# A change to a kernel

A Trainium2 kernel in raw Bass. Each change is traced through the code before it is run; then its result is given, and at the end why.

## The inputs

From the reference program:

~~~python
D_MODEL = 1024
BATCH = 1
SEQ = 512
DEPTH = 1
CHUNK = 64
Q_BLOCK = 128
FOX_HEADS = 8
FOX_HEAD_DIM = 64
FOX_WIDTH = FOX_HEADS * FOX_HEAD_DIM
GLA_HEADS = 4
GLA_KEY_DIM = 128
GLA_VAL_DIM = 256
GLA_QK_WIDTH = GLA_HEADS * GLA_KEY_DIM
GLA_V_WIDTH = GLA_HEADS * GLA_VAL_DIM
GLA_GATE_RANK = 16
GLA_GATE_TEMP = 16.0
GLA_NORM_EPS = 1e-5
PEER_HEADS = 8
PEER_N_KEYS = 128
PEER_N_EXPERTS = PEER_N_KEYS * PEER_N_KEYS
PEER_QUERY_DIM = 256
PEER_HALF = PEER_QUERY_DIM // 2
PEER_TOPK = 16
PEER_TOKEN_BLOCK = 128
ALPHA = (2.0 * DEPTH) ** 0.25
BETA = (8.0 * DEPTH) ** -0.25
LN_EPS = 1e-5
IN_SPLIT_SIZES = (FOX_WIDTH, FOX_WIDTH, FOX_WIDTH, FOX_HEADS,
                  GLA_QK_WIDTH, GLA_QK_WIDTH, GLA_V_WIDTH, GLA_V_WIDTH, GLA_GATE_RANK,
                  D_MODEL, D_MODEL)
IN_WIDTH = sum(IN_SPLIT_SIZES)
IN_SPLIT_POINTS = tuple(int(v) for v in np.cumsum(IN_SPLIT_SIZES)[:-1])
kernel_name = "hybrid_fox_gla_peer_block"
_drawn_inputs = setup_inputs
def setup_inputs(seed: int = 0) -> dict:
    key = jax.random.key(seed)
    ks = jax.random.split(key, 17)
    f32 = jnp.float32
    nrm = lambda k, shape: jax.random.normal(k, shape, f32)
    L = DEPTH
    return {
        "x": nrm(ks[0], (BATCH, SEQ, D_MODEL)),
        "w_in": nrm(ks[1], (L, D_MODEL, IN_WIDTH)) * D_MODEL ** -0.5,
        "fox_f_bias": 3.0 + 0.5 * nrm(ks[2], (L, FOX_HEADS)),
        "gla_gate_up": nrm(ks[3], (L, GLA_GATE_RANK, GLA_QK_WIDTH)) * GLA_GATE_RANK ** -0.5,
        "gla_gate_bias": 0.1 * nrm(ks[4], (L, GLA_QK_WIDTH)),
        "gla_norm_gain": 1.0 + 0.02 * nrm(ks[5], (L, GLA_HEADS, GLA_VAL_DIM)),
        "w_out_fox": nrm(ks[6], (L, FOX_WIDTH, D_MODEL)) * FOX_WIDTH ** -0.5,
        "w_out_gla": nrm(ks[7], (L, GLA_V_WIDTH, D_MODEL)) * GLA_V_WIDTH ** -0.5,
        "w_out": nrm(ks[8], (L, D_MODEL, D_MODEL)) * (D_MODEL ** -0.5 * BETA),
        "ln1_gain": 1.0 + 0.02 * nrm(ks[9], (L, D_MODEL)),
        "ln1_bias": 0.02 * nrm(ks[10], (L, D_MODEL)),
        "peer_w_query": nrm(ks[11], (L, D_MODEL, PEER_HEADS, PEER_QUERY_DIM)) * D_MODEL ** -0.5,
        "peer_sub_keys": nrm(ks[12], (L, PEER_HEADS, 2, PEER_N_KEYS, PEER_HALF)) * PEER_HALF ** -0.5,
        "peer_expert_u": nrm(ks[13], (L, PEER_N_EXPERTS, D_MODEL)) * D_MODEL ** -0.5,
        "peer_expert_v": nrm(ks[14], (L, PEER_N_EXPERTS, D_MODEL)) * BETA,
        "ln2_gain": 1.0 + 0.02 * nrm(ks[15], (L, D_MODEL)),
        "ln2_bias": 0.02 * nrm(ks[16], (L, D_MODEL)),
    }
def setup_inputs(seed=0):
    import zlib
    import numpy as np
    out = dict(_drawn_inputs(seed))
    spreads = {}
    factors = {'gla_norm_gain': 3.729, 'ln2_gain': 2.862, 'ln2_bias': 2.858}
    for name, (base, spread) in spreads.items():
        noise = np.random.default_rng([zlib.crc32(name.encode()), seed]).standard_normal(out[name].shape)
        drawn = base * np.exp(spread * noise) if base else spread * noise
        out[name] = __import__('jax').numpy.asarray(drawn.astype(out[name].dtype))
    for name, factor in factors.items():
        out[name] = (out[name] * factor).astype(out[name].dtype)
    return out
~~~

## The kernel

This version passes the check below. Parts that the changes do not touch are left out, as marked.

~~~python
from contextlib import ExitStack
import concourse.bass as bass
from concourse import mybir
ALU = mybir.AluOpType
ACT = mybir.ActivationFunctionType
AX = mybir.AxisListType
F32 = mybir.dt.float32
F32R = mybir.dt.float32r
BF16 = mybir.dt.bfloat16
U32 = mybir.dt.uint32
P = 128
D = 1024
S = 512
KC = D // P
TB = S // P
# ... lines 16 to 22 left out
PH = 8
NKEY = 128
TOPK = 16
HP = 2 * PH
# ... lines 27 to 30 left out
QW = 1024
RING = 8
STAGE = 4
UNIT = 4
NUNIT = NKEY // UNIT
KIB = 1024
NPICK = PH * TOPK
ND = S - P
GB = 32
GT = 4
NGB = ND // GB
# ... lines 42 to 85 stand in the diff
        def at(name, shape, dt, kib):
            return nc.alloc_sbuf_tensor_at(name, shape, dt, offset=origin + int(kib * KIB))
        stage = at("stage", [P, STAGE, QW], F32, 0)
        w_hi = at("w_hi", [P, RING, QW], F32R, 16)
        w_lo = at("w_lo", [P, RING, QW], F32R, 48)
        x_hi = at("x_hi", [P, KC, S], F32R, 80)
        x_lo = at("x_lo", [P, KC, S], F32R, 96)
        Q = 112
        small_sb = at("small_sb", [P, KC, SMALL], F32, Q + 0)
        glrT = at("glrT", [GRANK + 1, S], F32, Q + 1.5)
        gate_up_sb = at("gate_up_sb", [GRANK + 1, GH * GK], F32, Q + 3.5)
        xT_raw = at("xT_raw", [P, KC, S], F32, Q + 48)
        f_hi = at("f_hi", [P, 4, S], F32R, Q + 0)
        f_lo = at("f_lo", [P, 4, S], F32R, Q + 8)
        fqT = at("fqT", [P, 4, S], F32, Q + 16)
        fkT = at("fkT", [P, 4, S], F32, Q + 24)
# ... lines 102 to 115 left out
        x1 = at("x1", [P, TB, D], F32, Q + 0)
        acc0 = at("acc0", [P, D], F32, Q + 16)
# ... lines 118 to 121 left out
        score = [at(f"score{t}", [P, HP, NKEY], F32, q) for t, q in enumerate((Q + 60, Q + 20, Q + 28, Q + 36))]
        cand = at("cand", [P, PH, TOPK * TOPK], F32, Q + 68)
        pick_keys = at("pick_keys", [P, 2, ND], BF16, Q + 76)
        gate_parts = at("gate_parts", [P, 3, ND], BF16, Q + 77.5)
        gat = at("gat", [P, GATHER, D], F32, Q + 44)
# ... lines 127 to 137 left out
        E = Q + 80
# ... lines 139 to 141 left out
        later = at("later", [P, P], F32, E + 1)
        iota_n = at("iota_n", [P, NKEY], F32, E + 1.5)
        tiny = at("tiny", [P, 256], F32, E + 2)
        head_sel_raw = at("head_sel_raw", [FH, FH, P], F32, Q + 8)
        head_sel = at("head_sel", [FH, FH, P], F32R, E + 3)
        cum_hi = at("cum_hi", [FH, S], F32R, Q + 6)
        cum_lo = at("cum_lo", [FH, S], F32R, Q + 14)
        gla_gain_sb = at("gla_gain_sb", [P, D], F32, E + 3)
        cum = at("cum", [FH, S], F32, E + 7)
        logf = at("logf", [FH, S], F32, E + 9)
        logf2 = at("logf2", [FH, S], F32, E + 11)
        zero_row = at("zero_row", [FH, S], F32, Q + 72)
        tmp = at("tmp", [P, 2, S], F32, E + 9)
        pT = at("pT", [P, 2, S], F32, E + 9)
        top_v = at("top_v", [P, HP, TOPK], F32, E + 3)
        top_i = at("top_i", [P, HP, TOPK], U32, E + 4)
        top_if = at("top_if", [P, HP, TOPK], F32, E + 5)
        best = at("best", [P, PH, TOPK], F32, E + 6)
        pos = at("pos", [P, PH, TOPK], U32, E + 6.5)
# ... lines 161 to 170 stand in the diff
        etot = tiny[:, 80:112].rearrange("p (h c) -> p h c", h=GH)
        negmax = tiny[:, 112:144]
        psums = tiny[:, 144:176]
        recips = tiny[:, 176:208]
        chunk_ind = tiny[:, 208:210]
        eps_col = tiny[:, 210:211]
        mv = tiny[:, 212:220].rearrange("p (t s) -> p t s", t=TB)
# ... lines 178 to 183 stand in the diff
        fox_bank = [bank[0], bank[1], bank[2], bank[7]]
        def sem(name):
            return ctx.enter_context(nc.semaphore(name))
        landed = [sem(f"landed{i}") for i in range(STAGE)]
        hi_done, split_done, quarter_used = sem("hi_done"), sem("split_done"), sem("quarter_used")
        const_made, pool_step = sem("const_made"), sem("pool_step")
        xt_in = [sem(f"xt_in{i}") for i in range(4)]
        small_in, gate_up_in, bias_in, gla_gain_in, gain_in = sem("small_in"), sem("gate_up_in"), sem("bias_in"), sem("gla_gain_in"), sem("gain_in")
        xt_hi, xt_split = sem("xt_hi"), sem("xt_split")
        sel_ready = sem("sel_ready")
        small_done, glr_ready, ff_ready, cum_ready = sem("small_done"), sem("glr_ready"), sem("ff_ready"), sem("cum_ready")
        aux_done, proj_evac = sem("aux_done"), sem("proj_evac")
        la_ready, kdec_ready = sem("la_ready"), sem("kdec_ready")
        fox_logits, fox_max, fox_exp, fox_norm = sem("fox_logits"), sem("fox_max"), sem("fox_exp"), sem("fox_norm")
        fox_turned, fox_pT, fox_pv, fox_hi, fox_split = sem("fox_turned"), sem("fox_pT"), sem("fox_pv"), sem("fox_hi"), sem("fox_split")
        kv_done, state_done, o_read, o_evac = sem("kv_done"), sem("state_done"), sem("o_read"), sem("o_evac")
        rms_sqrt, silu_ready, o_gated = sem("rms_sqrt"), sem("silu_ready"), sem("o_gated")
        wout_done = sem("wout_done")
        oT_done, oT_hi, oT_split = sem("oT_done"), sem("oT_hi"), sem("oT_split")
        sig_ready, merged, m_hi_done, m_split = sem("sig_ready"), sem("merged"), sem("m_hi_done"), sem("m_split")
        x_in, ln_var, ln_sqrt, x1_ready, acc_ready = sem("x_in"), sem("ln_var"), sem("ln_sqrt"), sem("x1_ready"), sem("acc_ready")
        x1T_done, x1T_hi, x1T_split = sem("x1T_done"), sem("x1T_hi"), sem("x1T_split")
        q_evac, keys_in = sem("q_evac"), sem("keys_in")
        sc_done, sc_evac = sem("sc_done"), sem("sc_evac")
# ... lines 208 to 214 stand in the diff
        gates_in = [sem("gates_in_a"), sem("gates_in_b")]
        act_in = [sem("act_in_a"), sem("act_in_b")]
        gelu_done, wt_mul, wt_hi_done, wt_done = sem("gelu_done"), sem("wt_mul"), sem("wt_hi_done"), sem("wt_done")
        ffn_done = sem("ffn_done")
        ln2_in, ln2_var, ln2_sqrt, y_ready, y_out = sem("ln2_in"), sem("ln2_var"), sem("ln2_sqrt"), sem("y_ready"), sem("y_out")
        act_step, dve_step = sem("act_step"), sem("dve_step")
        n_proj = 9 * 4
        first_merge = n_proj
        first_wout = first_merge + 4 * KC
# ... lines 224 to 231 stand in the diff
        def wait_product(eng, name, r):
            if name in AUX:
                eng.wait_ge(aux_done, 4 * AUX.index(name) + r + 1)
# ... lines 235 to 246 stand in the diff
            load_x(0)
            load_x(1)
            m = 0
            for n in range(first_expert):
# ... lines 251 to 258 left out
            for k in range(NKEY):
                load(first_expert + k, expert_uT[k])
            for k in range(NKEY):
                load(first_value + k, expert_v[k])
            for t in range(TB):
                sp.wait_ge(y_ready, t + 1)
                sp.dma_start(out[t * P:(t + 1) * P, :], acc0[:] if t == 0 else x1[:, t, :]).then_inc(y_out, 16)
            sp.wait_ge(y_out, 16 * TB)
        @block.gpsimd
        def _(pool):
            steps = [0]
            def step(ins):
                steps[0] += 1
                ins.then_inc(pool_step, 1)
                pool.wait_ge(pool_step, steps[0])
# ... lines 274 to 281 left out
            step(nc.gpsimd.affine_select(out=ident[:], in_=ident[:], compare_op=ALU.not_equal, fill=1.0, base=0,
                                         pattern=[[-1, P]], channel_multiplier=1))
            step(nc.gpsimd.affine_select(out=ident_b[:], in_=ident_b[:], compare_op=ALU.not_equal, fill=1.0, base=0,
                                         pattern=[[-1, P]], channel_multiplier=1))
            step(nc.gpsimd.affine_select(out=mask_b[:], in_=mask_b[:], compare_op=ALU.is_ge, fill=NEG, base=0,
                                         pattern=[[-1, P]], channel_multiplier=1))
            step(nc.gpsimd.affine_select(out=later[:], in_=later[:], compare_op=ALU.is_ge, fill=0.0, base=-1,
                                         pattern=[[-1, P]], channel_multiplier=1))
            step(nc.gpsimd.memset(later[CHUNK:P, 0:CHUNK], 0.0))
            step(nc.gpsimd.memset(chunk_ind[0:CHUNK, 0:1], 1.0))
# ... lines 292 to 324 stand in the diff
            def mm3(dst, l_hi, l_lo, r_hi, r_lo, first, last):
                mm(dst, l_lo, r_hi, start=first, stop=False)
                mm(dst, l_hi, r_lo, start=False, stop=False)
                return mm(dst, l_hi, r_hi, start=False, stop=last)
            quarter = [0]
            def columns(dst, a_hi, a_lo, kc=KC):
                n = quarter[0]
                pe.wait_ge(split_done, n + 1)
                s = n % RING
                for k in range(kc):
                    c = slice(k * P, (k + 1) * P)
                    ins = mm3(dst, w_hi[:, s, c], w_lo[:, s, c], a_hi[:, k, :], a_lo[:, k, :], k == 0, k == kc - 1)
                quarter[0] += 1
                return ins.then_inc(quarter_used, 1)
            def rows(dsts, a_hi, a_lo):
                for q in range(4):
                    n = quarter[0]
                    pe.wait_ge(split_done, n + 1)
                    s = n % RING
# ... lines 344 to 477 left out
            for t in range(TB):
                r = slice(t * P, (t + 1) * P)
                for half in range(2):
                    for k in range(KC):
                        n = first_wout + 4 * half + k // 2
                        if t == 0:
                            pe.wait_ge(split_done, n + 1)
# ... lines 485 to 497 left out
            for c in range(HP):
                if c >= 4:
                    pe.wait_ge(q_evac, c - 3)
                columns(bank[4 + c % 4][:], x_hi, x_lo)
            pe.wait_ge(q_evac, HP)
            pe.wait_ge(keys_in, 16)
            def key_scores(t):
                for g in range(4):
# ... lines 506 to 508 left out
                        hp = 4 * g + j
                        ins = mm(bank[4 + g][:, j * P:(j + 1) * P], qT[:, t, hp, :], keys[:, hp, :],
                                 start=True, stop=True)
                    ins.then_inc(sc_done, 1)
# ... lines 513 to 524 stand in the diff
                pe.wait_ge(picks_ready, t)
                if t >= 2:
                    pe.wait_ge(picks_evac, t - 1)
# ... lines 528 to 544 left out
            for tile in range(NKEY):
                if tile in TURN_AT:
                    turn_picks(TURN_AT[tile])
                score_tile(tile)
                for g in range(groups_by(tile - 1), groups_by(tile)):
                    gate_group(g)
            def value_part(v, b, half):
                n = first_value + v
                s, w = n % RING, v % WT
                r, c = slice((b - 1) * P, b * P), slice(half * 512, half * 512 + 512)
                return mm3(bank[2 * b + half][:], wt_hi[:, w, r], wt_lo[:, w, r], w_hi[:, s, c], w_lo[:, s, c],
                           v == 0, v == NKEY - 1)
# ... lines 557 to 569 stand in the diff
                    for v in range(NKEY - TAIL_TILES, NKEY):
                        ins = value_part(v, b, half)
                    ins.then_inc(ffn_done, 1)
        @block.scalar
        def _(sc):
            act_f = nc.scalar.activation
            steps = [0]
            def step(ins):
                steps[0] += 1
                ins.then_inc(act_step, 1)
                sc.wait_ge(act_step, steps[0])
            next_hi = [0]
            def round_quarter(n, slot, width, land, free):
                sc.wait_ge(landed[slot % STAGE], land)
                if free is not None:
                    sc.wait_ge(quarter_used, free)
                act_f(w_hi[:, slot, 0:width], stage[:, slot % STAGE, 0:width], ACT.Copy).then_inc(hi_done, 1)
# ... lines 587 to 596 left out
            for k in range(KC):
# ... lines 598 to 601 left out
                act_f(x_hi[:, k, :], xT_raw[:, k, :], ACT.Copy).then_inc(xt_hi, 1)
# ... lines 603 to 655 left out
            for i in range(NS + 5):
                if i < NS:
# ... lines 658 to 661 left out
                    act_f(probs[:, i % 4, 0:w], fox_bank[i % 4][:, 0:w], ACT.Exp, bias=negmax[:, i:i + 1],
                          accum_out=psums[:, i:i + 1]).then_inc(fox_exp, 1)
# ... lines 664 to 675 left out
            for t in range(TB):
# ... lines 677 to 679 left out
                for half in range(2):
                    b = bank[4 + 2 * (t % 2) + half]
                    act_f(o[:, t, half * 512:half * 512 + 512], b[:], ACT.Copy)
                    for j in range(2):
                        ins = act_f(tmp[:, half, j * GV:(j + 1) * GV], b[:, j * GV:(j + 1) * GV], ACT.Square,
                                    accum_out=ss[:, 4 * t + 2 * half + j:4 * t + 2 * half + j + 1])
# ... lines 686 to 715 left out
            sc.dma_start(x1[:], x.rearrange("(t p) d -> p t d", p=P)).then_inc(x_in, 16)
            ahead(first_wout + 7)
            round_merged(KC - 1)
            sc.dma_start(keys[:], keysT).then_inc(keys_in, 16)
            sc.wait_ge(m_split, KC)
            sc.dma_start(ln_g1[:], ln1_gain.broadcast_to([P, D])).then_inc(gain_in, 16)
            sc.dma_start(ln_b1[:], ln1_bias.broadcast_to([P, D])).then_inc(gain_in, 16)
# ... lines 723 to 734 left out
            for c in range(HP):
# ... lines 736 to 738 left out
                if c == 0:
                    act_f(acc0[:], x1[:, 0, :], ACT.Copy, scale=ALPHA).then_inc(acc_ready, 1)
            for t in range(TB):
                for g in range(4):
                    sc.wait_ge(sc_done, 4 * t + g + 1)
                    act_f(score[t][:, 4 * g:4 * g + 4, :],
# ... lines 745 to 748 left out
            def evac_picks(t):
                r = slice((t - 1) * P, t * P)
                sc.wait_ge(picks_turned, t)
                act_f(pick_keys[:, :, r], bank[2][:, 0:2 * P].rearrange("p (a t) -> p a t", a=2), ACT.Copy)
                act_f(gate_parts[:, 0, r], bank[2][:, 2 * P:3 * P], ACT.Copy).then_inc(picks_evac, 1)
            def gelu_tile(t):
# ... lines 755 to 764 stand in the diff
                if j == 0 and b >= 2:
                    sc.wait_ge(gm_written[b % 2], 16 * (b // 2))
                act_f(gstage[b % 2][:, :, GT * j:GT * j + GT],
                      bank[4 + g % 4][:].rearrange("p (t i) -> p i t", t=GT), ACT.Copy).then_inc(gm_evac, 1)
                if j == GB // GT - 1:
                    sc.wait_ge(gm_evac, g + 1)
                    sc.dma_start(gate_dram[:, :, b, :].rearrange("u p c -> p u c"),
                                 gstage[b % 2][:, :, :].rearrange("p (u c) t -> p u (c t)", c=UNIT)).then_inc(gm_written[b % 2], 16)
            def load_unit(u):
                for parity in range(2):
# ... lines 775 to 782 stand in the diff
                    sc.wait_ge(quarter_used, first_value + v - WT + 1)
                act_f(wt_hi[:, v % WT, :], act[:, v // UNIT % 2, v % UNIT, :], ACT.Copy).then_inc(wt_hi_done, 1)
            last_group_tile = FIRST_GATE + GATE_SPAN - 1
            for t in range(NKEY):
                if t in EXP_AT:
                    exp_gates(EXP_AT[t])
                if t in TURN_AT:
                    evac_picks(TURN_AT[t])
                gelu_tile(t)
                ahead(first_expert + t + 4)
                store_tile(t)
                for g in range(groups_by(t - 1), groups_by(t)):
# ... lines 795 to 800 left out
                if t == NKEY - 2:
# ... lines 802 to 805 left out
            for v in range(1, NKEY):
                round_weight(v)
                if v + 3 < NKEY:
                    ahead(first_value + v + 3)
# ... lines 810 to 820 stand in the diff
                    normalize(0)
            for t in range(1, TB):
                normalize(t)
        @block.vector
        def _(dve):
            v = nc.vector
            steps = [0]
            def step(ins):
                steps[0] += 1
                ins.then_inc(dve_step, 1)
                dve.wait_ge(dve_step, steps[0])
            for k in range(KC):
                dve.wait_ge(xt_hi, k + 1)
                v.tensor_tensor(x_lo[:, k, :], xT_raw[:, k, :], x_hi[:, k, :], ALU.subtract).then_inc(xt_split, 1)
            step(v.memset(zero_row[:], 0.0))
            dve.wait_ge(ff_ready, 1)
            step(v.scalar_tensor_tensor(out=logf[:], in0=logf[:], scalar=0.0, in1=logf2[:], op0=ALU.min, op1=ALU.subtract))
            step(v.tensor_tensor_scan(cum[:], logf[:], zero_row[:], 0.0, ALU.add, ALU.add))
            step(v.tensor_copy(cum_hi[:], cum[:]))
            v.tensor_tensor(cum_lo[:], cum[:], cum_hi[:], ALU.subtract).then_inc(cum_ready, 1)
            for r in range(TB):
                dve.wait_ge(proj_evac, 8 + r + 1)
                v.scalar_tensor_tensor(out=la[:, r, :], in0=la[:, r, :], scalar=0.0, in1=tmp[:, r % 2, :],
                                       op0=ALU.min, op1=ALU.subtract).then_inc(la_ready, 1)
            for r in range(TB):
                dve.wait_ge(proj_evac, 20 + r + 1)
                v.tensor_tensor(kdec[:, r, :], kdec[:, r, :], tmp[:, r % 2, :], ALU.mult).then_inc(kdec_ready, 1)
            NS = FH * TB
            for i in range(NS + 5):
# ... lines 850 to 853 left out
                if 1 <= i < NS + 1:
# ... lines 855 to 858 left out
                    v.tensor_scalar(probs[:, s % 4, 0:w], probs[:, s % 4, 0:w], recips[:, s:s + 1], None,
                                    ALU.mult).then_inc(fox_norm, 1)
                if i >= 5 and (i - 5) % 8 == 7:
                    c = (i - 5) // 8
                    dve.wait_ge(fox_hi, c + 1)
                    v.tensor_tensor(f_lo[:, c, :], bank[5 + c % 2][:], f_hi[:, c, :], ALU.subtract).then_inc(fox_split, 1)
            for c in range(NCH):
                for h in range(GH):
# ... lines 867 to 871 left out
                    else:
                        dve.wait_ge(state_done, 4 * (c - 1) + h + 1)
                        v.scalar_tensor_tensor(out=state[:, c % 2, h, :], in0=state[:, 1 - c % 2, h, :],
                                               scalar=etot[:, h, c:c + 1], in1=bank[h][:, 0:GV],
                                               op0=ALU.mult, op1=ALU.add).then_inc(state_done, 1)
# ... lines 877 to 885 left out
            for r in range(8):
# ... lines 887 to 889 left out
                v.tensor_tensor(o[:, t, c], o[:, t, c], tmp[:, r % 2, :], ALU.mult).then_inc(o_gated, 1)
            for k in range(KC):
                dve.wait_ge(oT_hi, k + 1)
                v.tensor_tensor(o_lo[:, k, :], bank[k][:], o_hi[:, k, :], ALU.subtract).then_inc(oT_split, 1)
            def split_merged(d):
                dve.wait_ge(m_hi_done, d + 1)
                v.tensor_tensor(m_lo_parts[d // 4][:, d % 4, :], sig_b[:, d % 2, :], m_hi[:, d, :],
                                ALU.subtract).then_inc(m_split, 1)
            for d in range(KC):
# ... lines 899 to 903 left out
                v.tensor_tensor(sig_b[:, d % 2, :], sig_a[:, d % 2, :], sig_b[:, d % 2, :], ALU.add).then_inc(merged, 1)
# ... lines 905 to 912 left out
            def norm_apply(src, t, gain, bias, var, sqrt, done):
# ... lines 914 to 918 left out
                v.scalar_tensor_tensor(out=src, in0=src, scalar=sd[:, t:t + 1], in1=bias[:],
                                       op0=ALU.mult, op1=ALU.add).then_inc(done, 1)
            def split_x1(t):
                for half in range(2):
                    dve.wait_ge(x1T_hi, 2 * t + half + 1)
                    k = slice(4 * half, 4 * half + 4)
                    v.tensor_tensor(x_lo[:, k, t * P:(t + 1) * P], bank[2 * t + half][:].rearrange("p (k t) -> p k t", k=4),
                                    x_hi[:, k, t * P:(t + 1) * P], ALU.subtract).then_inc(x1T_split, 1)
            dve.wait_ge(x_in, 16)
            dve.wait_ge(gain_in, 32)
            for t in range(TB):
                for half in range(2):
# ... lines 931 to 934 left out
                    c = slice(half * 512, half * 512 + 512)
                    ins = v.scalar_tensor_tensor(out=x1[:, t, c], in0=x1[:, t, c], scalar=ALPHA, in1=bank[2 * t + half][:],
                                                 op0=ALU.mult, op1=ALU.add)
                step(ins)
                norm_stats(x1[:, t, :], t).then_inc(ln_var, 1)
                norm_apply(x1[:, t, :], t, ln_g1, ln_b1, ln_var, ln_sqrt, x1_ready)
                if t >= 1:
                    split_x1(t - 1)
# ... lines 943 to 999 stand in the diff
                ti = top_if[:].rearrange("p (h s) k -> p h s k", s=2)
                eq = cand[:].rearrange("p h (k o) -> p h k o", o=TOPK)
# ... lines 1002 to 1014 stand in the diff
                gx = ijg[:, t % 2, 2, :].rearrange("p (h k) -> p h k", h=PH)
                step(v.tensor_reduce(gsum, gx, AX.X, ALU.add))
                step(v.reciprocal(grec, gsum))
                share = grec.unsqueeze(2).broadcast_to(heads)
                if t == 0:
                    step(v.tensor_tensor(g0.rearrange("p (h k) -> p h k", h=PH), gx, share, ALU.mult))
                else:
                    v.tensor_tensor(gx, gx, share, ALU.mult).then_inc(picks_ready, 1)
            def split_gates(t):
                r = slice((t - 1) * P, t * P)
                dve.wait_ge(picks_evac, t)
# ... lines 1026 to 1054 stand in the diff
            keys_of = iota_g[:].unsqueeze(1).broadcast_to(pairs)
            def by_pair(values):
                return values.rearrange("p (b t) -> p b t", t=2).unsqueeze(2).broadcast_to(pairs)
            def one_hots(g):
                tok = slice(GT * g, GT * g + GT)
# ... lines 1060 to 1064 left out
                for part in range(3):
                    ins = v.tensor_tensor(oh_gate[:, g % 2, part], oh_i[:, g % 2],
                                          by_pair(gate_parts[:, part, tok]), ALU.mult)
                ins.then_inc(oh_ready, 1)
            for g in range(NGROUP):
# ... lines 1070 to 1077 stand in the diff
                    dve.wait_ge(gates_in[u % 2], 16 * (u // 2 + 1))
                    dve.wait_ge(act_in[u % 2], 16 * (u // 2 + 1))
                a = act[:, u % 2, k, :].rearrange("p (b t) -> p b t", b=NGB)
                v.tensor_tensor(a, a, gates[:, u % 2, :, k, :], ALU.mult).then_inc(wt_mul, 1)
            def weight_low(w):
# ... lines 1083 to 1105 stand in the diff
                    norm_apply(acc0[:], 0, ln_g2, ln_b2, ln2_var, ln2_sqrt, y_ready)
            for t in range(1, TB):
                for half in range(2):
                    c = slice(half * 512, half * 512 + 512)
                    dve.wait_ge(ffn_done, 2 * (t - 1) + half + 1)
                    ins = v.scalar_tensor_tensor(out=x1[:, t, c], in0=x1[:, t, c], scalar=ALPHA, in1=bank[2 * t + half][:],
                                                 op0=ALU.mult, op1=ALU.add)
                step(ins)
                norm_stats(x1[:, t, :], t).then_inc(ln2_var, 1)
                norm_apply(x1[:, t, :], t, ln_g2, ln_b2, ln2_var, ln2_sqrt, y_ready)
def kernel(**inputs):
# ... lines 1117 to 1119 left out
    def of(name):
        return np.ascontiguousarray(inputs[name])[0]
    x = of("x")
    w_in = of("w_in")
    widths = [512, 512, 512, FH, GH * GK, GH * GK, D, D, GRANK, D, D]
    at = [sum(widths[:i]) for i in range(len(widths))]
# ... lines 1126 to 1129 left out
    def rows(w, half, q):
# ... lines 1131 to 1134 left out
    quarters += [rows(w, half, q) for w in (gv, gg) for half in range(2) for q in range(4)]
    w_gla, w_fox, w_out = of("w_out_gla"), of("w_out_fox"), of("w_out")
    for d in range(D // P):
        quarters += [columns(mga, d), columns(mgb, d), columns(w_gla, d)]
    quarters += [rows(w_out, half, q) for half in range(2) for q in range(4)]
    w_query = of("peer_w_query").reshape(D, HP * P)
    quarters += [columns(w_query, c) for c in range(HP)]
    arrays = {
        "xT": x.reshape(S, KC, P).transpose(2, 1, 0),
        "x": x.reshape(S, D),
        "mix_stream": np.stack(quarters),
        "fox_stream": np.stack([columns(w_fox, d) for d in range(D // P)]),
        "small_w": np.concatenate([ff, ff, ff, ff, glr], axis=1).reshape(KC, P, SMALL).transpose(1, 0, 2),
        "fox_f_bias": of("fox_f_bias")[None],
        "gate_up": of("gla_gate_up"),
        "gate_bias": of("gla_gate_bias")[None],
        "gla_gain": of("gla_norm_gain").reshape(1, D),
        "ln1_gain": of("ln1_gain")[None], "ln1_bias": of("ln1_bias")[None],
# ... lines 1153 to 1159 stand in the diff
    nc = bacc.Bacc("TRN2", target_bir_lowering=False, num_devices=1)
    args = {k: nc.dram_tensor(f"in_{k}", a.shape, mybir.dt.from_np(a.dtype), kind="ExternalInput").ap()
            for k, a in arrays.items()}
    out = nc.dram_tensor("out_0", (S, D), F32, kind="ExternalOutput").ap()
    build(nc, out=out, **args)
    r = run_bass_kernel_spmd(nc, [{f"in_{k}": a for k, a in arrays.items()}], core_ids=[0])
    return r.results[0]["out_0"].reshape(1, S, D)
~~~

## The check

Each version is built for the chip and then run in the instruction-level simulator with its race detector on. The run must end, and the outputs must be finite and agree with the reference within bounds. A version can fail by a data race, a semaphore race, a deadlock, NaN or inf, wrong values, a read of memory that it has not written, or a refusal by the build. The simulator fills memory that was never written with NaN and refuses most reads of bytes that still belong to an earlier tile.

## Change 1, to the kernel above

~~~diff
--- before.py
+++ after.py
@@ -42,44 +42,25 @@
 NGROUP = ND // GT
 WT = 5
 GATHER = 4
-TOPK0_END = 12.5
-TOPK_SPAN = 19.6
-TOPK_TICKS = 16
-EXP_AT = {14: 0, 31: 1, 50: 2, 68: 3}
-TURN_AT = {43: 1, 62: 2, 74: 3}
-FIRST_GATE = 75
-GATE_SPAN = 46
-TAIL_TICKS = NPICK - 3 * TOPK_TICKS - 2 * NGROUP // 3
-FIRST_VTICK = 5
-LAST_VTICK = 117
-LN_LOAD = 118
+EXP_AT = {9: 0, 20: 1, 32: 2, 44: 3}
+TURN_AT = {27: 1, 39: 2, 50: 3}
+FIRST_GATE = 50
+GATE_SPAN = 48
+CHUNK_PICKS = 16
+FIRST_PICK = 10
+LAST_PICK = 116
 LN_FIRST = 121
 TAIL_TILES = 4
 def groups_by(tile):
     return max(0, min(NGROUP, (tile - FIRST_GATE + 1) * NGROUP // GATE_SPAN))
-def gate_ticks(g):
-    return 2 * (g + 1) // 3
-def vticks_by(v):
-    if v < FIRST_VTICK:
-        return 0
-    return min(NPICK, (v - FIRST_VTICK + 1) * NPICK // (LAST_VTICK - FIRST_VTICK + 1))
-def gathers_by_tile():
-    when = []
-    for t in (1, 2, 3):
-        for i in range(TOPK_TICKS):
-            when.append(int(TOPK0_END + TOPK_SPAN * (t - 1) + (i + 0.5) * TOPK_SPAN / TOPK_TICKS))
-    for tile in range(NKEY):
-        for g in range(groups_by(tile - 1), groups_by(tile)):
-            when += [tile] * (gate_ticks(g) - gate_ticks(g - 1) if g else gate_ticks(0))
-    for i in range(TAIL_TICKS):
-        when.append(FIRST_GATE + GATE_SPAN + i * 6 // TAIL_TICKS)
-    for v in range(NKEY):
-        when += [NKEY + v] * (vticks_by(v) - vticks_by(v - 1))
-    return when
+def picks_by(v):
+    return max(0, min(NPICK, (v - FIRST_PICK + 1) * NPICK // (LAST_PICK - FIRST_PICK + 1)))
+def on_vector(tile):
+    return tile >= NKEY and (tile - NKEY) % 2 == 1
 def build(nc, xT, x, mix_stream, fox_stream, small_w, fox_f_bias, gate_up, gate_bias, gla_gain,
-          ln1_gain, ln1_bias, ln2_gain, ln2_bias, keysT, expert_uT, expert_u, expert_v, out):
+          ln1_gain, ln1_bias, ln2_gain, ln2_bias, keysT, expert_uT, expert_v, out):
     gate_dram = nc.dram_tensor("gate_scratch", [NUNIT, P, NGB, UNIT * GB], F32, kind="Internal").ap()
-    act_dram = nc.dram_tensor("activation_scratch", [NUNIT, P, UNIT, ND], F32, kind="Internal").ap()
+    act_dram = nc.dram_tensor("activation_scratch", [NKEY, P, S], F32, kind="Internal").ap()
     with ExitStack() as ctx:
         origin = (nc.sbuf_base + 127) // 128 * 128
         ctx.enter_context(nc.sbuf_tensor("arena", [P, (411 * KIB // 2 + 128) // 4], F32))
@@ -161,10 +142,11 @@
         pos_i = at("pos_i", [P, 2, PH, TOPK], U32, E + 4)
         pos_f = at("pos_f", [P, 2, PH, TOPK], F32, E + 3)
         ijg = at("ijg", [P, 2, 3, P], F32, E + 7)
-        spare = at("spare", [P, P], F32, E + 10)
+        aidx = at("aidx", [P, NPICK], U32, E + 10)
+        spare = at("spare", [P, P], F32, E + 10.5)
         eidx = at("eidx", [P, NPICK], U32, E + 0.5)
-        s_dot = at("s_dot", [P, NPICK], F32, E + 1)
-        act_out = [at("act_out_a", [P, ND], F32, E + 10.5), at("act_out_b", [P, ND], F32, E + 12)]
+        weight = at("weight", [P, NPICK], F32, E + 1)
+        act_out = [at("act_out_a", [P, S], F32, Q + 56), at("act_out_b", [P, S], F32, Q + 58)]
         stats = tiny[:, 0:48]
         ss = tiny[:, 48:64]
         rs = tiny[:, 64:80]
@@ -178,6 +160,7 @@
         sd = tiny[:, 220:224]
         f_bias = tiny[0:FH, 224:225]
         g0 = tiny[:, 64:64 + NPICK]
+        token = tiny[:, 226:227]
         gsum = tiny[:, 232:240]
         grec = tiny[:, 240:248]
         bank = [ctx.enter_context(nc.psum_tensor(f"bank{i}", [P, 512], F32)) for i in range(8)]
@@ -208,7 +191,8 @@
         best_ready, gate_exp, picks_ready, picks_turned = sem("best_ready"), sem("gate_exp"), sem("picks_ready"), sem("picks_turned")
         picks_evac, parts_ready, eidx_ready = sem("picks_evac"), sem("parts_ready"), sem("eidx_ready")
         gathered = [sem(f"gathered{i}") for i in range(GATHER)]
-        picked, s_gelu = sem("picked"), sem("s_gelu")
+        act_got = [sem(f"act_got{i}") for i in range(NPICK // CHUNK_PICKS)]
+        picked, value_split = sem("picked"), sem("value_split")
         oh_made, oh_ready, gm_done, gm_evac = sem("oh_made"), sem("oh_ready"), sem("gm_done"), sem("gm_evac")
         gm_written = [sem("gm_written_a"), sem("gm_written_b")]
         act_written = [sem("act_written_a"), sem("act_written_b")]
@@ -224,8 +208,6 @@
         first_query = first_wout + 8
         first_expert = first_query + HP
         first_value = first_expert + NKEY
-        gather_tile = gathers_by_tile()
-        assert len(gather_tile) == 2 * NPICK and gather_tile == sorted(gather_tile)
         PT_UNITS = ["fq", "fk", "z", "fv", "gk", "sfx", "gq", "tot", "gv0", "gv1"]
         AUX = ["z", "sfx", "tot"]
         STREAMED = [name for name in PT_UNITS if name not in AUX] + ["gg0", "gg1"]
@@ -235,12 +217,18 @@
             else:
                 by_column = name in ("fq", "fk", "gq")
                 eng.wait_ge(quarter_used, 4 * STREAMED.index(name) + (r + 1 if by_column else 4))
+        def wait_split(eng, n):
+            tile = n - first_expert
+            if on_vector(tile):
+                eng.wait_ge(value_split, sum(on_vector(k) for k in range(tile + 1)))
+            else:
+                eng.wait_ge(split_done, n + 1 - sum(on_vector(k) for k in range(tile + 1)))
         block = ctx.enter_context(nc.Block())
         @block.sync
         def _(sp):
             def load(n, src, width=QW):
                 if n >= STAGE:
-                    sp.wait_ge(split_done, n - STAGE + 1)
+                    wait_split(sp, n - STAGE)
                 sp.dma_start(stage[:, n % STAGE, 0:width], src).then_inc(landed[n % STAGE], 16)
             def load_x(j):
                 sp.dma_start(xT_raw[:, 2 * j:2 * j + 2, :], xT[:, 2 * j:2 * j + 2, :]).then_inc(xt_in[j], 16)
@@ -292,33 +280,47 @@
             step(nc.gpsimd.memset(chunk_ind[CHUNK:P, 1:2], 1.0))
             step(nc.gpsimd.affine_select(out=head_sel_raw[:], in_=head_sel_raw[:], compare_op=ALU.not_equal, fill=-1.0, base=0,
                                          pattern=[[-1, FH], [0, P]], channel_multiplier=1))
+            step(nc.gpsimd.iota(token[:], pattern=[[0, 1]], base=0, channel_multiplier=1,
+                                allow_small_or_imprecise_dtypes=True))
             nc.gpsimd.iota(iota_n[:], pattern=[[1, NKEY]], base=0, channel_multiplier=0,
                            allow_small_or_imprecise_dtypes=True).then_inc(const_made, 1)
             def split_low(n, slot, width):
                 pool.wait_ge(hi_done, n + 1)
                 nc.gpsimd.tensor_tensor(w_lo[:, slot, 0:width], stage[:, slot % STAGE, 0:width],
                                         w_hi[:, slot, 0:width], ALU.subtract).then_inc(split_done, 1)
-            gathers = [0]
-            def gather(table):
-                g = gathers[0]
-                if g == 0:
-                    pool.wait_ge(sc_done, 4 * TB)
-                    pool.wait_ge(eidx_ready, 1)
-                if g >= GATHER:
-                    pool.wait_ge(picked, g - GATHER + 1)
-                k = g % NPICK
-                nc.gpsimd.indirect_dma_start(out=gat[:, g % GATHER, :], out_offset=None, in_=table,
-                                             in_offset=bass.IndirectOffsetOnAxis(ap=eidx[:, k:k + 1], axis=0)
-                                             ).then_inc(gathered[g % GATHER], 16)
-                gathers[0] += 1
             for n in range(first_expert):
                 fox = first_merge <= n < first_wout and (n - first_merge) % 4 == 3
                 split_low(n, n % RING, 512 if fox else QW)
-            values = expert_v.rearrange("e p c -> (e p) c")
+            acts = act_dram.rearrange("i j (t o) -> (i j t) o", o=1)
+            rows = expert_v.rearrange("e p c -> (e p) c")
+            def gather_act(k):
+                nc.gpsimd.indirect_dma_start(out=weight[:, k:k + 1], out_offset=None, in_=acts,
+                                             in_offset=bass.IndirectOffsetOnAxis(ap=aidx[:, k:k + 1], axis=0)
+                                             ).then_inc(act_got[k // CHUNK_PICKS], 16)
+            def gather_row(k):
+                if k >= GATHER:
+                    pool.wait_ge(picked, k - GATHER + 1)
+                nc.gpsimd.indirect_dma_start(out=gat[:, k % GATHER, :], out_offset=None, in_=rows,
+                                             in_offset=bass.IndirectOffsetOnAxis(ap=eidx[:, k:k + 1], axis=0)
+                                             ).then_inc(gathered[k % GATHER], 16)
+            acts_due, rows_due = 0, 0
             for tile in range(2 * NKEY):
-                split_low(first_expert + tile, (first_expert + tile) % RING, QW)
-                while gathers[0] < 2 * NPICK and gather_tile[gathers[0]] + 4 <= tile:
-                    gather(expert_u if gathers[0] < NPICK else values)
+                n, v = first_expert + tile, tile - NKEY
+                if not on_vector(tile):
+                    split_low(n, n % RING, QW)
+                if v == FIRST_PICK - 6:
+                    pool.wait_ge(eidx_ready, 1)
+                    for parity in range(2):
+                        pool.wait_ge(act_written[parity], 16 * NKEY // 2)
+                while acts_due < min(NPICK, 4 * (v - FIRST_PICK + 7), picks_by(v - 4) + 2 * CHUNK_PICKS):
+                    gather_act(acts_due)
+                    acts_due += 1
+                while rows_due < picks_by(v - 4):
+                    gather_row(rows_due)
+                    rows_due += 1
+            while rows_due < NPICK:
+                gather_row(rows_due)
+                rows_due += 1
         @block.tensor
         def _(pe):
             mm, tr = nc.tensor.matmul, nc.tensor.transpose
@@ -513,12 +515,12 @@
             def score_tile(tile):
                 n = first_expert + tile
                 s = n % RING
-                pe.wait_ge(split_done, n + 1)
+                wait_split(pe, n)
                 if tile >= 2:
                     pe.wait_ge(gelu_done, tile - 1)
                 for c in range(KC):
                     w = slice(c * P, (c + 1) * P)
-                    ins = mm3(bank[tile % 2][:, 0:ND], w_hi[:, s, w], w_lo[:, s, w], x_hi[:, c, P:S], x_lo[:, c, P:S],
+                    ins = mm3(bank[tile % 2][:], w_hi[:, s, w], w_lo[:, s, w], x_hi[:, c, :], x_lo[:, c, :],
                               c == 0, c == KC - 1)
                 ins.then_inc(quarter_used, 1)
             def turn_picks(t):
@@ -557,13 +559,14 @@
             pe.wait_ge(gm_evac, NGROUP)
             pe.wait_ge(parts_ready, TB - 1)
             for v in range(NKEY - TAIL_TILES):
-                pe.wait_ge(split_done, first_value + v + 1)
+                wait_split(pe, first_value + v)
                 pe.wait_ge(wt_done, v + 1)
                 for b in range(1, TB):
                     for half in range(2):
                         ins = value_part(v, b, half)
                 ins.then_inc(quarter_used, 1)
-            pe.wait_ge(split_done, first_value + NKEY)
+            wait_split(pe, first_value + NKEY - 2)
+            wait_split(pe, first_value + NKEY - 1)
             pe.wait_ge(wt_done, NKEY)
             for b in range(1, TB):
                 for half in range(2):
@@ -755,10 +758,10 @@
                 sc.wait_ge(quarter_used, first_expert + t + 1)
                 if t >= 2:
                     sc.wait_ge(act_written[t % 2], 16 * (t // 2))
-                act_f(act_out[t % 2][:], bank[t % 2][:, 0:ND], ACT.Gelu).then_inc(gelu_done, 1)
+                act_f(act_out[t % 2][:], bank[t % 2][:], ACT.Gelu).then_inc(gelu_done, 1)
             def store_tile(t):
                 sc.wait_ge(gelu_done, t + 1)
-                sc.dma_start(act_dram[t // UNIT, :, t % UNIT, :], act_out[t % 2][:]).then_inc(act_written[t % 2], 16)
+                sc.dma_start(act_dram[t], act_out[t % 2][:]).then_inc(act_written[t % 2], 16)
             def evac_group(g):
                 b, j = divmod(g, GB // GT)
                 sc.wait_ge(gm_done, g + 1)
@@ -775,8 +778,8 @@
                     sc.wait_ge(act_written[parity], 16 * (2 * u + 2))
                 sc.dma_start(gates[:, u % 2].rearrange("p b c t -> p (b c t)"),
                              gate_dram[u].rearrange("p b c -> p (b c)")).then_inc(gates_in[u % 2], 16)
-                sc.dma_start(act[:, u % 2].rearrange("p c t -> p (c t)"),
-                             act_dram[u].rearrange("p c t -> p (c t)")).then_inc(act_in[u % 2], 16)
+                sc.dma_start(act[:, u % 2], act_dram[UNIT * u:UNIT * u + UNIT, :, P:S].rearrange("c p t -> p c t")
+                             ).then_inc(act_in[u % 2], 16)
             def round_weight(v):
                 sc.wait_ge(wt_mul, v + 1)
                 if v >= WT:
@@ -810,11 +813,8 @@
                 if v % UNIT == 0 and v // UNIT + 1 < NUNIT:
                     sc.wait_ge(wt_done, v)
                     load_unit(v // UNIT + 1)
-                if v == 2:
+                if v == LN_FIRST - 2:
                     sc.wait_ge(picked, NPICK)
-                    act_f(s_dot[:], s_dot[:], ACT.Gelu).then_inc(s_gelu, 1)
-                if v == LN_LOAD + 1:
-                    sc.wait_ge(picked, 2 * NPICK)
                     sc.dma_start(ln_g2[:], ln2_gain.broadcast_to([P, D])).then_inc(ln2_in, 16)
                     sc.dma_start(ln_b2[:], ln2_bias.broadcast_to([P, D])).then_inc(ln2_in, 16)
                 if v == LN_FIRST + 1:
@@ -943,57 +943,47 @@
             split_x1(TB - 1)
             square = [P, PH, TOPK, TOPK]
             heads = [P, PH, TOPK]
-            ticks = [0]
-            def score_pick():
-                g = ticks[0]
-                row = gat[:, g % GATHER, :]
-                dve.wait_ge(gathered[g % GATHER], 16 * (g // GATHER + 1))
-                v.tensor_tensor_reduce(row, row, x1[:, 0, :], 1.0, 0.0, ALU.mult, ALU.add,
-                                       accum_out=s_dot[:, g:g + 1]).then_inc(picked, 1)
-                ticks[0] += 1
-            def add_pick():
-                g = ticks[0]
-                k = g - NPICK
-                dve.wait_ge(gathered[g % GATHER], 16 * (g // GATHER + 1))
-                dve.wait_ge(picked, g)
-                v.scalar_tensor_tensor(out=acc0[:], in0=gat[:, g % GATHER, :], scalar=s_dot[:, k:k + 1], in1=acc0[:],
+            def add_pick(k):
+                dve.wait_ge(gathered[k % GATHER], 16 * (k // GATHER + 1))
+                if k >= 1:
+                    dve.wait_ge(picked, k)
+                v.scalar_tensor_tensor(out=acc0[:], in0=gat[:, k % GATHER, :], scalar=weight[:, k:k + 1], in1=acc0[:],
                                        op0=ALU.mult, op1=ALU.add).then_inc(picked, 1)
-                ticks[0] += 1
-            def top16(vals, idx, src, rows_n, tick):
+            def weigh_picks(c):
+                r = slice(c * CHUNK_PICKS, (c + 1) * CHUNK_PICKS)
+                dve.wait_ge(act_got[c], 16 * CHUNK_PICKS)
+                step(v.tensor_tensor(weight[:, r], weight[:, r], g0[:, r], ALU.mult))
+            def top16(vals, idx, src, rows_n):
                 for a in range(rows_n):
                     ins = v.max(vals[:, a, 0:8], src[:, a, :])
                 step(ins)
                 for a in range(rows_n):
                     ins = v.max_index(idx[:, a, 0:8], vals[:, a, 0:8], src[:, a, :])
-                tick()
                 step(ins)
                 for a in range(rows_n):
                     ins = v.match_replace(src[:, a, :], vals[:, a, 0:8], src[:, a, :], NEG_REPLACE)
-                tick()
                 step(ins)
                 for a in range(rows_n):
                     ins = v.max(vals[:, a, 8:16], src[:, a, :])
-                tick()
                 step(ins)
                 for a in range(rows_n):
                     ins = v.max_index(idx[:, a, 8:16], vals[:, a, 8:16], src[:, a, :])
-                tick()
                 return ins
-            def first_level(t, tick):
+            def first_level(t):
                 dve.wait_ge(sc_evac, 4 * t + 4)
-                step(top16(top_v, top_i, score[t], HP, tick))
+                step(top16(top_v, top_i, score[t], HP))
                 v.tensor_copy(top_if[:], top_i[:])
                 tv = top_v[:].rearrange("p (h s) k -> p h s k", s=2)
                 step(v.tensor_tensor(
                     cand[:].rearrange("p h (a b) -> p h a b", a=TOPK),
                     tv[:, :, 0, :].unsqueeze(3).broadcast_to(square), tv[:, :, 1, :].unsqueeze(2).broadcast_to(square), ALU.add))
-            def second_level(t, tick):
-                step(top16(best, pos, cand, PH, tick))
+            def second_level(t):
+                step(top16(best, pos, cand, PH))
                 if t >= 3:
                     dve.wait_ge(picks_turned, t - 2)
                 v.tensor_tensor(ijg[:, t % 2, 2, :].rearrange("p (h k) -> p h k", h=PH), best[:],
                                 best[:, :, 0:1].broadcast_to(heads), ALU.subtract).then_inc(best_ready, 1)
-            def decode(t, tick):
+            def decode(t):
                 v.tensor_scalar(pos_i[:, 0, :, :], pos[:], 4, None, ALU.logical_shift_right)
                 step(v.tensor_scalar(pos_i[:, 1, :, :], pos[:], TOPK - 1, None, ALU.bitwise_and))
                 step(v.tensor_copy(pos_f[:], pos_i[:]))
@@ -1002,13 +992,10 @@
                 for a in range(2):
                     ins = v.tensor_tensor(eq, pos_f[:, a, :, :].unsqueeze(3).broadcast_to(square),
                                           iota_n[:, 0:TOPK].unsqueeze(1).unsqueeze(1).broadcast_to(square), ALU.is_equal)
-                    tick()
                     step(ins)
                     ins = v.tensor_tensor(eq, eq, ti[:, :, a, :].unsqueeze(2).broadcast_to(square), ALU.mult)
-                    tick()
                     step(ins)
                     ins = v.tensor_reduce(ijg[:, t % 2, a, :].rearrange("p (h k) -> p h k", h=PH), eq, AX.X, ALU.add)
-                    tick()
                     step(ins)
             def finish_gates(t):
                 dve.wait_ge(gate_exp, t + 1)
@@ -1026,29 +1013,22 @@
                 step(v.tensor_tensor(spare[:], bank[2][:, 2 * P:3 * P], gate_parts[:, 0, r], ALU.subtract))
                 step(v.tensor_copy(gate_parts[:, 1, r], spare[:]))
                 v.tensor_tensor(gate_parts[:, 2, r], spare[:], gate_parts[:, 1, r], ALU.subtract).then_inc(parts_ready, 1)
-            def no_pick():
-                pass
-            due = [0]
-            def pick_in_turn():
-                due[0] += TOPK_TICKS
-                if due[0] >= 14:
-                    due[0] -= 14
-                    score_pick()
-            first_level(0, no_pick)
-            second_level(0, no_pick)
-            decode(0, no_pick)
+            first_level(0)
+            second_level(0)
+            decode(0)
             step(v.scalar_tensor_tensor(out=spare[:], in0=ijg[:, 0, 0, :], scalar=float(NKEY), in1=ijg[:, 0, 1, :],
                                         op0=ALU.mult, op1=ALU.add))
-            v.tensor_copy(eidx[:], spare[:]).then_inc(eidx_ready, 1)
+            v.tensor_copy(eidx[:], spare[:])
+            step(v.tensor_scalar(spare[:], spare[:], float(S), None, ALU.mult))
+            step(v.tensor_scalar(spare[:], spare[:], token[:], None, ALU.add))
+            v.tensor_copy(aidx[:], spare[:]).then_inc(eidx_ready, 1)
             for t in range(1, TB):
-                first_level(t, pick_in_turn)
+                first_level(t)
                 finish_gates(t - 1)
-                second_level(t, pick_in_turn)
+                second_level(t)
                 if t >= 2:
                     split_gates(t - 1)
-                decode(t, pick_in_turn)
-                while ticks[0] < TOPK_TICKS * t:
-                    score_pick()
+                decode(t)
             finish_gates(TB - 1)
             step(v.tensor_copy(iota_g[:], iota_n[:].unsqueeze(2).broadcast_to([P, NKEY, 2])))
             pairs = [P, GT // 2, NKEY, 2]
@@ -1070,8 +1050,6 @@
                 if g == 8:
                     split_gates(TB - 1)
                 one_hots(g)
-                while ticks[0] < TOPK_TICKS * (TB - 1) + gate_ticks(g):
-                    score_pick()
             def weigh(w):
                 u, k = divmod(w, UNIT)
                 if k == 0:
@@ -1083,23 +1061,27 @@
                 dve.wait_ge(wt_hi_done, w + 1)
                 v.tensor_tensor(wt_lo[:, w % WT, :], act[:, w // UNIT % 2, w % UNIT, :], wt_hi[:, w % WT, :],
                                 ALU.subtract).then_inc(wt_done, 1)
-            while ticks[0] < NPICK - 4:
-                score_pick()
+            def split_value(tile):
+                n = first_expert + tile
+                dve.wait_ge(hi_done, n + 1)
+                v.tensor_tensor(w_lo[:, n % RING, :], stage[:, n % STAGE, :], w_hi[:, n % RING, :],
+                                ALU.subtract).then_inc(value_split, 1)
+            split_value(NKEY + 1)
             weigh(0)
-            while ticks[0] < NPICK:
-                score_pick()
             for w in range(NKEY):
                 if w + 1 < NKEY:
                     weigh(w + 1)
                 weight_low(w)
-                if w == FIRST_VTICK - 1:
-                    dve.wait_ge(s_gelu, 1)
+                if w + 3 < NKEY and on_vector(NKEY + w + 3):
+                    split_value(NKEY + w + 3)
+                if w == FIRST_PICK:
                     dve.wait_ge(acc_ready, 1)
-                    step(v.tensor_tensor(s_dot[:], s_dot[:], g0, ALU.mult))
-                while ticks[0] < NPICK + vticks_by(w):
-                    add_pick()
+                for k in range(picks_by(w - 1), picks_by(w)):
+                    if k % CHUNK_PICKS == 0:
+                        weigh_picks(k // CHUNK_PICKS)
+                    add_pick(k)
                 if w == LN_FIRST:
-                    dve.wait_ge(picked, 2 * NPICK)
+                    dve.wait_ge(picked, NPICK)
                     norm_stats(acc0[:], 0).then_inc(ln2_var, 1)
                 if w == LN_FIRST + 2:
                     dve.wait_ge(ln2_in, 32)
@@ -1153,7 +1135,6 @@
         "ln2_gain": of("ln2_gain")[None], "ln2_bias": of("ln2_bias")[None],
         "keysT": of("peer_sub_keys").reshape(HP, NKEY, P).transpose(2, 0, 1),
         "expert_uT": of("peer_expert_u").reshape(NKEY, NKEY, KC, P).transpose(0, 3, 2, 1).reshape(NKEY, P, D),
-        "expert_u": of("peer_expert_u"),
         "expert_v": of("peer_expert_v").reshape(NKEY, NKEY, D),
     }
     arrays = {k: np.ascontiguousarray(a) for k, a in arrays.items()}
~~~

### Trace

1. The hunks in order.
 - Schedule constants: `EXP_AT`, `TURN_AT`, `FIRST_GATE=50`, `GATE_SPAN=48`; new `picks_by` and `on_vector`; tick helpers removed.
 - `act_dram` becomes [128,128,512]; `expert_u` dropped from signature and arrays.
 - SBUF: `aidx` at E+10, `spare` moved to E+10.5, `weight` replaces `s_dot` at E+1, `act_out` moved to Q+56 and Q+58; `token` at tiny column 226.
 - Semaphores: `act_got` (8) and `value_split` added, `s_gelu` removed.
 - `wait_split` used by the sync loads and the PE.
 - Pool: iota of `token`; activation gathers and value-row gathers replace the two-table gather.
 - PE: `score_tile` covers 512 tokens in banks 0 and 1.
 - ACT: Gelu, store and unit load widened; the `s_dot` Gelu dropped.
 - DVE: ticks removed, `aidx` computed, `split_value`, `weigh_picks`, new `add_pick`.

2. SBUF placement. `act_out` is 512*4 = 2 KiB each, Q+56..Q+60. `gat` is 4 slots of 4 KiB, Q+44..Q+60, so `act_out` lies on slot 3. Can a row gather land while a store still reads it? Row gathers start when `picks_by(v - 4)` is nonzero, at v=14. At v=4 the Pool executed `pool.wait_ge(act_written[parity], 16 * NKEY // 2)` for both parities: 1024 is 64 stores each, all of them. That line closes it.

3. The removed `pool.wait_ge(sc_done, 4 * TB)` kept gathers off whatever key scoring reads, and `act_out` now enters that region at tile 0. The placement of `qT` and `keys` is left out. The writer is ACT, and ACT itself runs `sc.wait_ge(sc_done, 4 * t + g + 1)` through 16 before any `gelu_tile`. `score[0]` starts at Q+60, so it only touches the edge.

4. E area. `ijg` is 3 KiB, E+7..E+10; `aidx` 512 B to E+10.5; `spare` to E+11, inside bytes that `act_out_a` used before. `weight` ends at E+1.5 where `iota_n` starts. Tiny columns near 226: `sd` 220..223, `f_bias` 224, `gsum` from 232. `token` is free of them, and `g0` is 64..191.

5. `token` is written by a Pool `step` before the iota of `iota_n` that raises `const_made`. Its DVE reader comes after `decode(0)`, which reads `iota_n`; whatever orders that read orders this one. In addition, DVE's data descend from `split_done` increments issued by Pool after the iota.

6. Index arithmetic. `eidx` = i*128 + j. `expert_uT[i]` gives partition j of the product, so `act_dram[i]` is [j, token], and the flat index is (i*128+j)*512 + p. Maximum 8388607, below 2^24, exact in fp32. Then `v.tensor_copy(eidx[:], spare[:])` is followed with no wait by an in-place write of `spare`. Is that a hazard? Likely not: it is write-after-read on one engine; the Trainium skill's VectorE page says the next op does not start until the pipe empties, and its measured stale case is read-after-write, but it calls that gap no data-visibility fence and is silent on write-after-read. The read-after-write pairs on `spare` both carry `step`. `eidx_ready` rides on the later copy, after two completed steps.

7. `wait_split` counts. For n below first_expert = 36+32+8+16 = 92 the sum is empty, giving n+1. Tile 129: `value_split` 1. Tile 130: 222+1-1 = 222 Pool splits. Tile 254: 63 vector tiles removed. Tile 255: `value_split` 64. DVE issues 129 first, then w+3 for even w: 131 at w=0, 255 at w=124. All 64, in order.

8. `w_lo` slots now written by two engines. Tile 129 is n=221, slot 5, earlier n=213. DVE waits `hi_done` n+1, and ACT raised it after `quarter_used` freed the slot in `round_quarter`. The exact `free` value is in a left-out line but unchanged. Stage slot n%4 is reloaded only after `wait_split(sp, n - STAGE)`.

9. Could DVE, ACT, Pool and sync form a cycle? `ahead` appears inclusive (`ahead(first_wout + 7)` is the last output quarter); at ACT t=126 it reaches tile 130, and `split_value(NKEY + 1)` needs tile 129, so it precedes any `round_weight`. At DVE w, even, split of value w+3 needs ACT's v=w, which needs `wt_mul` w+1, raised at w-1. Its load needs the split of w-1, done by DVE at w-4. `quarter_used` for w-5 needs `wt_done` w-4. No later DVE work is required.

10. Picks. `picks_by(9)`=0, `picks_by(10)`=128//107=1, `picks_by(116)`=128. For picks at w, Pool must reach v=w+4; an even such tile needs ACT's v=w+1, which needs `wt_mul` w+2, raised by `weigh(w + 1)` before the picks. For w=116, v=120 needs ACT v=117, before ACT blocks at v=119 on `picked` 128. `gather_row(k)` waits `picked` k-3, so slot k%4 has been read; `gathered` reaches 16*(k//4+1) with one DMA in flight per slot.

11. Activation gathers. v=3 gives bound 0, v=4 gives 4, v=7 gives 16, v=14 gives min(128,44,33)=33. `weigh_picks(0)` at w=10 waits `act_got[0]` 256, the total of 16 DMAs; a full total cannot be met partially. Chunk 1 starts at w=24: k=16 needs 32 acts, and Pool by v=28 has issued `picks_by(24)`+32 = 49. Columns differ per gather, and DVE rewrites only its finished chunk, then `step`. `add_pick` takes the scalar after that, and chains `acc0` by `picked`, following `acc_ready` at w=10. The Trainium skill does not bound an indirect source of 8388608 one-element rows, so builder acceptance is a small residual risk.

12. PSUM. `bank[tile % 2][:]` is 512 fp32 columns, 2 KiB, exactly one bank. Transposed picks use bank 2, gates 4..7, so columns 384..511 have no other user. Gelu reads the full bank before `pe.wait_ge(gelu_done, tile - 1)` lets it be rewritten. `x_hi[:, c, :]` includes tokens 0..127, which the query columns already read.

13. New schedule. PE turn 1 at tile 27 needs `picks_ready` 1, hence `gate_exp` 2 from ACT t=20; turn 2 at 39 needs t=32; turn 3 at 50 needs t=44. ACT t=27 needs only PE's turn at 27. `split_gates(1)` precedes `finish_gates(2)` in DVE order, so bank 2 is read before turn 2. At tile 50 two groups follow turn 3; `split_gates(3)` at g=8 needs ACT's evacuation at t=50, which is available. Tile 97 reaches 96 groups.

14. Unit loads. Tiles 4u..4u+3 give two stores per parity, matching `16 * (2 * u + 2)`; the source slice P:S has 384 tokens like `act`. `ln_g2` loads at v=119 after all picks; DVE needs it at w=123.

15. No fault emerges. The riskiest new access is `act_out` sharing `gat` slot 3 together with the DRAM gather of activations; both are closed by the Pool's two `act_written` waits. The forecast is a pass, the remaining doubt being the large one-element gather, the unprinted layout and the write-after-read on `spare`.

Verdict before the run: it passes the check (chance of passing: 84 in 100).

### Result

The version passed the check. It also gave the right result on a Trainium2 chip.

## Why change 1 passed

A near version failed with a semaphore race:

~~~text
SemaphoreRace: Pool (I-1444) increments semaphore 176:act_got_a from 256 to 272 and is not ordered after DVE (I-17561)'s wait for it >= 256, which can be met by Pool (I-1338) (incremented it to 16), Pool (I-1341) (incremented it to 32), Pool (I-1344) (incremented it to 48), Pool (I-1347) (incremented it to 64), Pool (I-1350) (incremented it to 80), Pool (I-1353) (incremented it to 96), Pool (I-1356) (incremented it to 112), Pool (I-1359) (incremented it to 128), Pool (I-1364) (incremented it to 144), Pool (I-1367) (incremented it to 160), Pool (I-1370) (incremented it to 176), Pool (I-1373) (incremented it to 192), Pool (I-1376) (incremented it to 208), Pool (I-1379) (incremented it to 224), [cut]
~~~

From that version to this one:

~~~diff
--- before.py
+++ after.py
@@ -192,5 +192,5 @@
         picks_evac, parts_ready, eidx_ready = sem("picks_evac"), sem("parts_ready"), sem("eidx_ready")
         gathered = [sem(f"gathered{i}") for i in range(GATHER)]
-        act_got = [sem("act_got_a"), sem("act_got_b")]
+        act_got = [sem(f"act_got{i}") for i in range(NPICK // CHUNK_PICKS)]
         picked, value_split = sem("picked"), sem("value_split")
         oh_made, oh_ready, gm_done, gm_evac = sem("oh_made"), sem("oh_ready"), sem("gm_done"), sem("gm_evac")
@@ -297,5 +297,5 @@
                 nc.gpsimd.indirect_dma_start(out=weight[:, k:k + 1], out_offset=None, in_=acts,
                                              in_offset=bass.IndirectOffsetOnAxis(ap=aidx[:, k:k + 1], axis=0)
-                                             ).then_inc(act_got[k // CHUNK_PICKS % 2], 16)
+                                             ).then_inc(act_got[k // CHUNK_PICKS], 16)
             def gather_row(k):
                 if k >= GATHER:
@@ -952,5 +952,5 @@
             def weigh_picks(c):
                 r = slice(c * CHUNK_PICKS, (c + 1) * CHUNK_PICKS)
-                dve.wait_ge(act_got[c % 2], 16 * CHUNK_PICKS * (c // 2 + 1))
+                dve.wait_ge(act_got[c], 16 * CHUNK_PICKS)
                 step(v.tensor_tensor(weight[:, r], weight[:, r], g0[:, r], ALU.mult))
             def top16(vals, idx, src, rows_n):
~~~

The easiest place to break is the completion count of the activation gathers, because Pool issues them ahead of DVE. At v=14 the bound is min(128, 44, 33) = 33, so Pool issues k=32, the first gather of chunk 2. The printed lines do not place that issue after DVE's `weigh_picks(0)` at w=10. The row gather of that trip comes later and, being k=0, has no `picked` wait. ACT's rounding likely needs only `wt_mul` 12, which `weigh(w + 1)` raises before the picks.

In the near version, chunks 0 and 2 shared `act_got_a`. Sixteen gathers bring it to 256 and k=32 brings it to 272, exactly the step the message calls not ordered after DVE's wait for 256. Here `act_got[k // CHUNK_PICKS]` gives each chunk its own semaphore. Its total is 16*16 = 256, equal to `dve.wait_ge(act_got[c], 16 * CHUNK_PICKS)`, so no other increment can meet that wait.

The message shows the deciding rule: a later DMA's increment past the value that a wait names must be ordered after that wait or after the increments that the wait counted. The Trainium skill's DMA page agrees: with two DMAs in flight on one semaphore, early engine completions of the later one can fill the count. The near version on a chip: not run. `gathered` is reused too, but `pool.wait_ge(picked, k - GATHER + 1)` orders each reuse after DVE's wait.

The trace in hindsight. The decisive step is 11: it counts 16 DMAs to a total of 256 per chunk semaphore and says a full total "cannot be met partially". It does not remark that k=32 runs ahead of the wait, though its own 33 shows it.

Step 1, "Gelu, store and unit load widened": the unit load still moves 384 tokens, now taken from the slice `P:S`, as step 14 says. Step 6, "Maximum 8388607": the largest index formed is 16383*512 + 127 = 8388223. Also "the next op does not start until the pipe empties": the VectorE page adds that a next op that is not held starts earlier. Also "both carry `step`": three writes of `spare` carry it.

Step 9 guessed that `ahead` is inclusive; step 8 rested on an unprinted `free` value, step 3 on unprinted `qT` and `keys` placements. The result settles the one-element gather for this build, simulator run and chip run.

To carry over. When one engine issues batches of DMAs ahead of the engine that waits for them, check whether a later batch can increment the same semaphore while ordered neither after the earlier batch's wait nor after the increments that this wait counts; one semaphore per batch with an exact total removes the question.
